# A change to a kernel

A Trainium2 kernel in Tile. Each change is traced through the code before it is run; then its result is given, and at the end why.

## The inputs

From the reference program:

~~~python
D_MODEL = 1024
BATCH = 1
SEQ = 1024
DEPTH = 1
HEAD_DIM = 64
RWKV_WIDTH = D_MODEL // 2
RWKV_HEADS = RWKV_WIDTH // HEAD_DIM
DECAY_LORA = 64
ICLR_LORA = 64
RWKV_GN_EPS = 64e-5
NSA_WIDTH = D_MODEL // 4
NSA_HEADS = NSA_WIDTH // HEAD_DIM
N_BRANCH = 3
CMP_BLOCK = 32
CMP_STRIDE = 16
SEL_BLOCK = 64
SEL_TOPK = 16
WINDOW = 512
MEM_LEN = 256
MEM_WIDTH = D_MODEL // 4
MEM_HEADS = 4
MEM_HEAD_DIM = MEM_WIDTH // MEM_HEADS
MIX_WIDTH = RWKV_WIDTH + NSA_WIDTH + MEM_WIDTH
ROPE_THETA = 500000.0
ROPE_DIM = HEAD_DIM // 4
Q_BLOCK = 128
NORM_EPS = 1e-6
NEG_INF = -1e30
FORCE_SCORE = 1e4
RWKV_SIZES = (RWKV_WIDTH, RWKV_WIDTH, RWKV_WIDTH, RWKV_WIDTH, DECAY_LORA, ICLR_LORA)
NSA_SIZES = (NSA_WIDTH, NSA_WIDTH, NSA_HEADS * N_BRANCH) + (HEAD_DIM,) * 6
MEM_SIZES = (MEM_WIDTH, MEM_WIDTH)
RWKV_COLS = sum(RWKV_SIZES)
NSA_COLS = sum(NSA_SIZES)
MEM_COLS = sum(MEM_SIZES)
IN_COLS = RWKV_COLS + NSA_COLS + MEM_COLS
RET_WIDTH = D_MODEL // 2
RET_HEADS = 4
CONV_GROUPS = 8
def setup_inputs(seed=0):
    out = dict(first_inputs(seed))
    for name, value in second_inputs(seed + 1).items():
        if name != "x":
            out[name + "_2"] = value
    return out
def setup_inputs(seed=0):
    import zlib
    import numpy as np
    out = dict(_drawn_inputs(seed))
    spreads = {}
    factors = {'rwkv_w_up': 8.0,
     'rwkv_ln_b': 4.623,
     'nsa_gate_b': 3.035,
     'ret_gn_w_2': 4.198,
     'norm2_w_2': 2.793,
     'router_g_b_2': 5.733,
     'router_e_b_2': 7.725,
     'final_norm_w_2': 2.856}
    for name, (base, spread) in spreads.items():
        noise = np.random.default_rng([zlib.crc32(name.encode()), seed]).standard_normal(out[name].shape)
        drawn = base * np.exp(spread * noise) if base else spread * noise
        out[name] = jnp.asarray(drawn.astype(out[name].dtype))
    for name, factor in factors.items():
        out[name] = (out[name] * factor).astype(out[name].dtype)
    return out
~~~

## The kernel

This version passes the check below. Parts that the changes do not touch are left out, as marked.

~~~python
import math
from contextlib import ExitStack
import numpy as np
import concourse.bass as bass
import concourse.tile as tile
from concourse import mybir
F32 = mybir.dt.float32
F32R = mybir.dt.float32r
BF = mybir.dt.bfloat16
I32 = mybir.dt.int32
U32 = mybir.dt.uint32
AF = mybir.ActivationFunctionType
OP = mybir.AluOpType
AX = mybir.AxisListType
PSUM = bass.MemoryType.PSUM
T, D, P = 1024, 1024, 128
NT = T // P
KD = D // P
EPS = 1e-6
GN_EPS = 64e-5
NEG = -1e30
CS = 64
NCH = T // CS
HS = 4
NE = 64
CAP = 64
NOV = 32
NCOL = P
NOSLOT = 4096
DR = D + 16
GAMMA = [1.0 - 2.0 ** (-5.0 - h) for h in range(HS)]
def _rope(theta, half, n):
    inv = np.float32(theta) ** (-np.arange(half, dtype=np.float32) / np.float32(half))
    ang = np.arange(n, dtype=np.float32)[:, None] * inv.astype(np.float32)[None, :]
    return np.cos(ang).astype(np.float32), np.sin(ang).astype(np.float32)
# ... lines 36 to 78 left out
_GROUPS = (("causal", "edge", "causalT", "edgeT", "before", "ones"), ("ncos", "nsin", "tcos", "tsin", "tcaus", "gam"),
           ("iota", "slotv"))
_C = _constants()
_late = [k for g in _GROUPS for k in g]
_C = {**{k: v for k, v in _C.items() if k not in _late}, **{k: _C[k] for k in _late}}
_COFF = {}
# ... lines 85 to 88 left out
_GOFF = [_COFF[g[0]][0] for g in _GROUPS] + [_n]
CST = np.ascontiguousarray(np.concatenate(list(_C.values()), 1).astype(np.float32))
def body(tc, a, out, stop=None, dbg=None):
# ... lines 92 to 95 left out
    def pool(name, bufs, space=None, stack=None, **kw):
        if space is not None:
            kw["space"] = space
        if space is not bass.MemoryType.DRAM:
            kw["reuse_waits"] = "tile"
        return (stack or top).enter_context(tc.tile_pool(name=name, bufs=bufs, **kw))
# ... lines 102 to 104 left out
    def banks(stack, name, **tags):
        cur["pool"], cur["tags"] = pool(name, 1, PSUM, stack), tags
    def ps_tile(tag, name):
        n, b = cur["tags"][tag]
        return cur["pool"].tile([P, 512 * n], F32, tag=tag, bufs=b, name=name)
    def PS2(name):
        return ps_tile("p2", name)
    def P1(name):
        return ps_tile("p1", name)
    def Q1(name):
        return ps_tile("q1", name)
# ... lines 116 to 121 left out
    at = pool("at", 1, stack=s2, side="right")
    x0 = rw.tile([P, 3, D], F32, tag="E", name="x0")
    x0 = [x0[:, i] for i in range(3)] + [rw.tile([P, D], F32, tag="GT", name="x3")]
    cst = const.tile([P, _GOFF[0]], F32, name="cst")
# ... lines 126 to 128 left out
    def K(name):
        o, n = _COFF[name]
        return cst[:, o:o + n]
    def late(name):
        o, n = _COFF[name]
        return a["cst"][:, o:o + n]
    ident = K("ident")
    i64 = K("i64")
    maskb = const.tile([P, _GOFF[1] - _GOFF[0]], BF, name="maskb")
    causb, edgeb, causTb, edgeTb, beforeb, onesb = [maskb[:, x * P:(x + 1) * P] for x in range(6)]
    mhalf = const.tile([P, 64], F32, name="mhalf")
    nc.vector.memset(mhalf, -0.5)
    warm = const.tile([P, 1], F32, name="warm")
    nc.scalar.activation(warm, mhalf[:, 0:1], AF.Tanh)
    vec = const.tile([P, 224], F32, name="vec")
    nvec = [0]
    def vcol(n):
        nvec[0] += n
        return vec[:, nvec[0] - n:nvec[0]]
    def cols(src, n, eng=None):
        t = vcol(n)
        (eng or nc.gpsimd).dma_start(t, bass.AP(tensor=src.tensor, offset=src.offset, ap=[[1, P], [P, n]]),
                                     allow_slow_non_contiguous=True)
        return t
    def rsqrt(out_, in_, mul, add, tmp=None):
        n = 1
        for d in in_.shape[1:]:
            n *= d
        nc.vector.tensor_scalar(out_, in_, mul, add, op0=OP.mult, op1=OP.add)
        e = mhalf[0:in_.shape[0], :n]
        if len(in_.shape) > 2:
            e = e.rearrange("p (a b) -> p a b", a=in_.shape[1])
        nc.gpsimd.tensor_tensor(out_, out_, e, op=OP.pow)
    H2 = T // 2
    TH = NT // 2
    lohi = (slice(0, 64), slice(64, 128))
    ring = {"J": ["pj"], "V": ["v"]}
    turn = {"J": 0, "V": 0}
    def ring_tile(kind, name):
        turn[kind] += 1
        return ps_tile(ring[kind][turn[kind] % len(ring[kind])], name)
    def J1(name):
        return ring_tile("J", name)
    def V1(name):
        return ring_tile("V", name)
    def R1(name):
        return ps_tile("r", name)
    def S1(name):
        return ps_tile("s", name)
    def O1(name):
        return ps_tile("o", name)
    def load_w(src, parts, k0=0, kk=KD):
# ... lines 181 to 183 left out
        for h in range(2):
            hi, lo = [wp.tile([P, KD * P // 2], F32R, tag="w" + m, name="w" + m, bufs=4)[:, :g * n]
                      .rearrange("p (k n) -> p k n", k=g) for m in ("hi", "lo")]
            raw = wp.tile([P, KD * P // 2], F32, tag="wraw", name="wraw", bufs=4)[:, :g * n].rearrange("p (k n) -> p k n", k=g)
# ... lines 188 to 196 left out
    def row_rs(wk, xt, **kw):
        ss = wk.tile([P, 1], F32, tag="nss", name="nss", bufs=2)
        junk = wk.tile([P, D], BF, **{**dict(tag="junk", name="junk", bufs=1), **kw})
        nc.scalar.activation(junk, xt, AF.Square, accum_out=ss)
        rs = wk.tile([P, 1], F32, tag="nrs", name="nrs", bufs=2)
        rsqrt(rs, ss, 1.0 / D, EPS)
        return rs
    def row_gain(wk, name, src, bufs=1):
        t = wk.tile([P, D], F32, name=name, bufs=bufs)
        nc.sync.dma_start(t, bass.AP(tensor=src.tensor, offset=src.offset, ap=[[0, P], [1, D]]))
        return t
    def to_T(rows, hi, lo, gcol, t0=0):
        n = len(rows) * P
        t = slice(t0, t0 + n)
        for k in range(KD):
            pt = J1("ptr")
            for i, r in enumerate(rows):
                nc.tensor.transpose(pt[:, i * P:(i + 1) * P], r[:, k * P:(k + 1) * P], ident)
            nc.scalar.activation(hi[:, k, t], pt[:, 0:n], AF.Copy, scale=gcol[:, k:k + 1])
            nc.vector.scalar_tensor_tensor(lo[:, k, t], pt[:, 0:n], gcol[:, k:k + 1], hi[:, k, t].bitcast(F32),
                                           op0=OP.mult, op1=OP.subtract)
    first = []
    def proj(src, parts, hT=None):
        hT = hT or hTs
        n = sum(w for _, w in parts)
        ps = J1("pcm")
        for k, (wh, wl) in enumerate(first.pop() if first else load_w(src, parts)):
            for j, (w, h) in enumerate(((wh, hT[0]), (wh, hT[1]), (wl, hT[0]))):
                nc.tensor.matmul(ps[0:n], w, h[:, k], start=(k == 0 and j == 0), stop=(k == KD - 1 and j == 2))
        return ps[0:n]
# ... lines 227 to 232 left out
    def h_tiles(n=H2):
        return [hp.tile([P, KD, n], F32R, tag=f"h{m}", name=f"hT{m}") for m in "hl"]
    gcin = cols(a["norm_in_g"], KD, nc.scalar)
    memk = res.tile([P, 2, 256], F32, name="memk")
    memv = res.tile([P, 2, 256], F32, name="memv")
    def norm_row(xt):
        nc.vector.tensor_scalar(xt, xt, row_rs(wk1, xt, tag="put", bufs=3), None, op0=OP.mult)
    def norm_in(src, n, gcol, hi, lo):
        for i in range(0, n, 2):
            rows = []
            for j in range(i, i + 2):
                xt = wk1.tile([P, D], F32, tag="xr", name="xr", bufs=2)
                nc.sync.dma_start(xt, src[j * P:(j + 1) * P, :])
                norm_row(xt)
                rows.append(xt)
            to_T(rows, hi, lo, gcol, i * P)
            yield 4
# ... lines 250 to 258 left out
    identb = const.tile([P, P], BF, name="identb")
    nc.vector.tensor_copy(identb, ident)
    mu = cols(a["rwkv_mu"], 17, nc.sync)
    omu = const.tile([P, 17], F32, name="omu")
# ... lines 263 to 271 left out
    hka = const.tile([P, 4], F32, name="hka")
    oka = const.tile([P, 4], F32, name="oka")
    PCa = const.tile([P, 4, NCH], F32, name="PCa")
    edge = const.tile([P, 17], F32, name="edge")
    d_AR = dram.tile([NCH, P, 4, 2, CS], F32, name="d_AR")
    d_BK = dram.tile([NT, P, 4, 2, P], F32, name="d_BK")
    d_VA = dram.tile([NCH, 2, CS, 2, 4, CS], F32, name="d_VA")
    d_gb = dram.tile([NT, P, 2, 4, P], F32, name="d_gb")
    d_y = dram.tile([KD, P, T], F32, name="d_y")
    ch = lambda z: z.rearrange("p (c t) -> p c t", t=CS)
    by_tile = lambda z: z.rearrange("p (n t) -> p n t", t=P)
    def tmp1(name, n=H2, bufs=1, tag=None):
        return wk1.tile([P, n], F32, tag=tag or name, name=name, bufs=bufs)
    def put():
        return tmp1("put", bufs=3)
    def mixed(H, c0, j, t):
        ps = proj(w_in, [(c0, P)])
        m = mu[:, j:j + 1]
        nc.scalar.activation(t, ps, AF.Copy, scale=omu[:, j:j + 1])
        nc.vector.scalar_tensor_tensor(t[:, 1:], ps[:, 0:H2 - 1], m, t[:, 1:], op0=OP.mult, op1=OP.add)
        if H:
            nc.vector.scalar_tensor_tensor(t[:, 0:1], edge[:, j:j + 1], m, t[:, 0:1], op0=OP.mult, op1=OP.add)
        else:
            nc.vector.tensor_copy(edge[:, j:j + 1], ps[:, H2 - 1:H2])
        return t
    def by_token(H, p, x, src):
        pt = V1("pvt")
        for i in range(TH):
            nc.tensor.transpose(pt[:, i * P:(i + 1) * P], src[:, i * P:(i + 1) * P], ident)
        s = put()
        nc.scalar.activation(s, pt, AF.Copy)
        for c in range(2):
            for h in range(2):
                nc.sync.dma_start(d_VA[8 * H + c:8 * H + 8:2, h, :, x, p].rearrange("n t v -> t n v"),
                                  s[lohi[c]].rearrange("t (n h v) -> t n h v", n=TH, h=2)[:, :, h])
    def derive(H, p, lora, tw, rest):
        ts = slice(TH * H, TH * H + TH)
        pc_ = slice(p * P, (p + 1) * P)
        tiles = [slice(i * P, (i + 1) * P) for i in range(TH)]
        up = wk1.tile([P, 2, P], F32, tag="up", name="lup", bufs=2)
# ... lines 312 to 326 left out
        Pw = wk1.tile([P, 8, CS + 1], F32, tag="Pw", name="Pw")
# ... lines 328 to 343 left out
        ri = wk1.tile([P, 8], F32, tag="ri", name="ri")
# ... lines 345 to 383 left out
        def bonus():
            pbn = V1("pbn")
            nc.tensor.matmul(pbn, K("hsum"), r, start=True, stop=True)
            o = put()
            nc.vector.tensor_tensor(o, pbn, v, op=OP.mult)
            nc.sync.dma_start(d_gb[ts, :, 1, p].rearrange("n q t -> q n t"), by_tile(o))
        rest.append(bonus)
    def rwkv_proj(H):
        lora = mixed(H, 2048, 16, tmp1("lora"))
        tw = wk1.tile([65, H2], F32, tag="tw", name="tw")
        nc.vector.memset(tw[64:65], 1.0)
        nc.scalar.activation(tw[0:64], lora[0:64], AF.Tanh)
        yield 5
        rest = []
        for p in range(4):
            yield from derive(H, p, lora, tw, rest)
        rest.pop()()
    N0 = 2176
    M0 = N0 + 908
    ksT = res.tile([P, T], F32R, name="ksT")
    kwT = res.tile([P, T], F32R, name="kwT")
    vsw = res.tile([P, NT, 2, P], F32R, name="vsw")
    gl = res.tile([P, NT, 12], F32, name="gl")
    kcv = res.tile([P, 16 + H2], F32, name="kcv")
    cact = res.tile([P, 64], F32, name="cact")
    kcT, vcm = [[res.tile([P, 64], F32, name=f"{n}{H}") for H in range(2)] for n in ("kcT", "vcm")]
# ... lines 410 to 419 left out
    d_q = dram.tile([NT, P, 4, P], F32, name="d_q")
    d_qn = dram.tile([NT, P, 2, P], F32, name="d_qn")
    d_mq = dram.tile([NT, P, 2, P], F32, name="d_mq")
    d_gate = dram.tile([NT, P, 4, P], F32, name="d_gate")
    def compress(H):
# ... lines 425 to 434 left out
        for g in range(4):
            cw1 = wp.tile([P, KD * P // 2], F32, tag="wraw", name="cw1", bufs=4).rearrange("p (j o) -> p j o", j=8)
# ... lines 437 to 444 left out
        cth = wk1.tile([P, 32], F32, tag="cth", name="cth")
# ... lines 446 to 448 left out
        cw2 = wk1.tile([P, 2, 64], F32, tag="cw2", name="cw2")
# ... lines 450 to 464 left out
    def att_proj(H):
# ... lines 466 to 471 left out
        rope = wk1.tile([P, 2, H2], F32, tag="xr", name="rope", bufs=2)
        for x, n in enumerate(("ncos", "nsin")):
            nc.sync.dma_start(rope[:, x], late(n)[:, cs])
        def turned(src, eng):
            xs, xc = put(), tmp1("xc", tag="kn")
            eng.tensor_tensor(xs, src, rope[:, 1], op=OP.mult)
            eng.tensor_tensor(xc, src, rope[:, 0], op=OP.mult)
            yield 6
            pd = V1("pd")
            nc.tensor.matmul(pd, K("rot"), xs, start=True, stop=True)
            nc.vector.tensor_tensor(xc, pd, xc, op=OP.add)
            return xc
# ... lines 484 to 553 left out
    d_n = dram.tile([2, 4, 8, 4, 32, 32], F32, name="d_n")
    d_t = dram.tile([2, 2, 4, 8, 4, 32, 32], F32, name="d_t")
    AR = rw.tile([P, 2, 4, 3, CS], F32, name="AR")
    TT = rw.tile([P, 2, 4, CS], F32, name="TT")
# ... lines 558 to 560 left out
    def rtile(tag, shape, bufs=1, name=None):
        return rw.tile([P] + shape, F32, tag=tag, name=name or tag, bufs=bufs)
    def inverse(H):
        ts = slice(TH * H, TH * H + TH)
        for p in range(4):
            AB = rtile("BK", [2, H2], name="AB")
# ... lines 567 to 574 left out
            N = rtile("UV", [8, CS], name="N")
# ... lines 576 to 598 left out
    def rwkv_tile(i):
        H, c0 = i // TH, 2 * (i % TH)
        PC = [(p, c) for c in range(2) for p in range(4)]
# ... lines 602 to 604 left out
        BK = rtile("BK", [4, 2, P])
        nc.sync.dma_start(BK, d_BK[i])
        UV = rtile("UV", [2, 2, 4, CS])
# ... lines 608 to 620 left out
        E = rtile("E", [4, 2, 2, 192])
# ... lines 622 to 660 left out
        GT = rtile("GT", [8, P])
        for g in range(2):
# ... lines 663 to 668 left out
            W = rtile("W", [4, 64])
# ... lines 670 to 682 left out
        py = R1("pY")
# ... lines 684 to 705 left out
        Y = rtile("Y", [4 * P])
# ... lines 707 to 740 left out
    one16 = const.tile([16, P], F32R, name="one16")
    nc.vector.tensor_scalar(one16, ident[0:16], 0.0, 1.0, op0=OP.mult, op1=OP.add)
    def finish_heads(i, o, x):
        sqh = at.tile([P, 4, 64], F32, tag="sqh", name="sqh")
        nc.vector.tensor_tensor(sqh, o, o, op=OP.mult)
        st = at.tile([P, 4], F32, tag="st", name="st", bufs=2)
        nc.vector.tensor_reduce(st, sqh, axis=AX.X, op=OP.add)
        rsqrt(st, st, 4.0 / 64, 4 * EPS)
        sg = at.tile([P, 2, P], F32, tag="sg", name="sg", bufs=2)
# ... lines 750 to 760 left out
    def mem_tile(i):
        mq = at.tile([P, 2, P], F32, tag="qn", name="mq")
        nc.sync.dma_start(mq, d_mq[i])
        nm = at.tile([P, 4], F32, tag="nm", name="nm", bufs=2)
        dn = at.tile([P, 4], F32, tag="dn", name="dn", bufs=2)
        prs = []
        for e in range(2):
# ... lines 768 to 772 left out
            pr = at.tile([P, 2, 256], F32, tag="acc", name="prm", bufs=3)
# ... lines 774 to 779 left out
        for e in range(2):
# ... lines 781 to 784 left out
            pT = at.tile([P, 4, P], F32R, tag="pl", name="pTm", bufs=2).bitcast(F32)
# ... lines 786 to 794 left out
        o = at.tile([P, 4, 64], F32, tag="o", name="om", bufs=2)
# ... lines 796 to 799 left out
    def nsa_tile(i):
        H = i // TH
        qd = at.tile([P, 4 * P], F32, tag="acc", name="qd", bufs=3)
        nc.sync.dma_start(qd, d_q[i].rearrange("q h t -> q (h t)"))
        qn = at.tile([P, 2, P], F32, tag="qn", name="qn")
        nc.sync.dma_start(qn, d_qn[i])
        qh = at.tile([P, 4 * P], F32R, tag="qh", name="qh")
        nc.scalar.activation(qh, qd, AF.Copy)
        ql = at.tile([P, 4 * P], F32R, tag="ql", name="ql")
        nc.vector.tensor_sub(ql, qd, qh.bitcast(F32))
        den = at.tile([P, 4, 3], F32, tag="den", name="den", bufs=2)
        b0 = max(0, i - 4)
        sc = at.tile([P, 4, 64], F32, tag="sc", name="sc")
# ... lines 813 to 819 left out
        mc = at.tile([P, 4], F32, tag="mc", name="mc")
# ... lines 821 to 829 left out
        pcT = at.tile([P, 2, P], F32, tag="sqh", name="pcT")
        nc.scalar.activation(pcT, pt[:, 0:256].rearrange("p (c t) -> p c t", c=2), AF.Copy)
        yield 0.5
        o = at.tile([P, 4, 64], F32, tag="o", name="on", bufs=2)
# ... lines 834 to 838 left out
        def weight(br, d):
            nc.vector.tensor_scalar(den[:, :, br], d, 1e-30, None, op0=OP.max)
            nc.vector.reciprocal(den[:, :, br], den[:, :, br])
            nc.vector.tensor_tensor(den[:, :, br], den[:, :, br], gl[:, i].rearrange("p (h b) -> p h b", b=3)[:, :, br],
                                    op=OP.mult)
            return den[:, :, br:br + 1].to_broadcast([P, 4, 64])
        nc.vector.tensor_tensor(o, o, weight(0, den[:, :, 0]), op=OP.mult)
        yield 0.5
        mx = at.tile([P, 2, 4, 2], F32, tag="mx", name="mx")
        sm = at.tile([P, 2, 4, 2], F32, tag="sm", name="sm")
        for br, kT in enumerate((ksT, kwT)):
# ... lines 850 to 869 left out
            if len(cut) > 2:
                m, mb = at.tile([P, 4], F32, tag="mc", name="m"), mx[:, br]
                nc.vector.tensor_tensor(m, mb[:, :, 0], mb[:, :, 1], op=OP.min)
                nc.vector.tensor_tensor(mb, m[:, :, None].to_broadcast([P, 4, 2]), mb, op=OP.subtract)
                nc.scalar.activation(mb, mb, AF.Exp)
                nc.vector.tensor_tensor(sm[:, br], sm[:, br], mb, op=OP.mult)
                nc.vector.tensor_tensor(sm[:, br, :, 0], sm[:, br, :, 0], sm[:, br, :, 1], op=OP.add)
                nc.vector.tensor_copy(mb[:, :, 0], m)
        mm = at.tile([P, 2, 8], F32R, tag="mm", name="mm")
# ... lines 879 to 885 left out
        nms = at.tile([16, P], F32, tag="qn", name="nms")
        nc.vector.tensor_copy(nms, pt[0:16, 0:P])
        yield 0.204
        for br, kT in enumerate((ksT, kwT)):
            s0 = b0 if br else 0
            nmb = at.tile([16, 4, P], F32R, tag="nmb", name="nmb")
            nc.vector.tensor_tensor(nmb, nms[:, None, :].to_broadcast([16, 4, P]),
                                    nsel[:, br, :, None].to_broadcast([16, 4, P]), op=OP.mult)
            po = O1("poT")
            def with_v(b, ph, pl):
                for p_ in (ph, pl):
                    nc.tensor.matmul(po, vsw[:, b, br], p_, start=(b == s0 and p_ is ph), stop=(b == i and p_ is pl))
            ready = None
            for b in range(s0, i + 1):
                ps = S1("pS")
                blk = kT[:, b * P:(b + 1) * P]
                mask = causTb if b == i else edgeTb if br == 1 and b == i - 4 else None
                nc.tensor.matmul(ps, blk, qh, start=True, stop=False)
                nc.tensor.matmul(ps, blk, ql, start=False, stop=False)
# ... lines 905 to 908 left out
                ph = at.tile([P, 4 * P], F32R, tag="ph", name="ph", bufs=2)
                nc.scalar.activation(ph, ps, AF.Exp)
                pl, pf = at.tile([P, 4 * P], F32R, tag="pl", name="pl", bufs=2), at.tile([P, 4 * P], F32, tag="acc", name="pf", bufs=3)
# ... lines 912 to 921 left out
            oS = at.tile([P, 4 * P], F32R, tag="pl", name="oS", bufs=2).bitcast(F32)
# ... lines 923 to 929 left out
            t = at.tile([P, 4, 64], F32, tag="sqh", name="ob")
# ... lines 931 to 934 left out
    def recur(H):
        yield from inverse(H)
        for i in range(TH * H, TH * H + TH):
            yield from rwkv_tile(i)
        yield from ends.pop()
    def attend(H):
        for i in range(TH * H, TH * H + TH):
            yield from mem_tile(i)
            yield from nsa_tile(i)
    d_x1 = dram.tile([NT, P, D], F32, name="d_x1")
    d_y2 = dram.tile([KD, P, T], F32, name="d_y2")
    d_x2 = dram.tile([T, DR], F32, name="d_x2")
    w_in2 = a["w_in_2"][0]
    keep = const
    Sst = keep.tile([P, HS, P], F32, name="Sst")
    hist = keep.tile([P, 4, 2], F32, name="hist")
    rcon = keep.tile([P, _GOFF[3] - _GOFF[2]], F32, name="rcon")
    nc.gpsimd.dma_start(rcon, a["cst"][:, _GOFF[2]:_GOFF[3]])
    rc = {k: rcon[:, _COFF[k][0] - _GOFF[2]:_COFF[k][0] - _GOFF[2] + _COFF[k][1]] for k in _GROUPS[2]}
    ex = keep.tile([P, NT, 2], F32, name="ex")
    rank = keep.tile([P, NT, 2], F32, name="rank")
    cnt = [keep.tile([P, NE], F32, name=f"cnt{H}") for H in range(2)]
    idx0 = keep.tile([P, NE // 2], F32, name="idx0")
    idx2 = keep.tile([P, NE // 2], I32, name="idx2")
    idxt = keep.tile([P, NE // 2], I32, name="idxt")
    ovr2 = keep.tile([CAP, NOV], I32, name="ovr2")
    ovrt = keep.tile([CAP, NOV], I32, name="ovrt")
    eov = keep.tile([1, NOV + 1], I32, name="eov")
# ... lines 963 to 974 left out
    def out_proj(wk, H, wsrc, ysrc, rsrc, order, then=None):
        cs = slice(H2 * H, H2 * H + H2)
        rows = [wk.tile([P, D], F32, tag="rr", name="rr", bufs=4) for _ in range(TH)]
        def parts(g):
            ys = []
            for k in range(2):
                yh, yl = [wk.tile([P, H2], F32R, tag=f"y{m}", name=f"y{m}", bufs=4) for m in "hl"]
                yr = wp.tile([P, H2], F32, tag="wraw", name="yr", bufs=4)
                nc.sync.dma_start(yr, ysrc[2 * g + k, :, cs])
                nc.scalar.activation(yh, yr, AF.Copy)
                nc.vector.tensor_sub(yl, yr, yh.bitcast(F32))
                ys.append((yh, yl))
            return ys
# ... lines 988 to 1013 left out
    def close_first(H, wk, wg=None):
        gf = row_gain(wg or wk, "g", a["norm_final_g"])
        rows = yield from out_proj(wk, H, a["w_out"][0], d_y, lambda i: a["x"][0, i * P:(i + 1) * P, :], (2, 3, 0, 1))
        for i, rr in enumerate(rows):
            n = TH * H + i
            nc.vector.scalar_tensor_tensor(rr, rr, row_rs(wk, rr), gf, op0=OP.mult, op1=OP.mult)
            nc.sync.dma_start(d_x1[n], rr)
            if "x1" in dbg:
                nc.sync.dma_start(dbg["x1"][n * P:(n + 1) * P], rr)
            nc.scalar.activation(rr, rr, AF.Copy, scale=row_rs(wk, rr))
        return rows
    proj_ = proj
    def turn_rows(rows):
        h2 = h_tiles()
        to_T(rows, *h2, gc1)
        return h2
    def second_mixer(H, h2):
        proj = lambda src, parts: proj_(src, parts, h2)
        ts, cs = slice(TH * H, TH * H + TH), slice(H2 * H, H2 * H + H2)
        with ExitStack() as st:
            wk = pool("wkE", 1, stack=st)
            def tmp(name, bufs=1, tag=None):
                return wk.tile([P, H2], F32, tag=tag or name, name=name, bufs=bufs)
            rope = wk.tile([P, 2, H2], F32, name="rope2")
# ... lines 1038 to 1040 left out
            tcaus = wk.tile([P, P], F32, name="tcaus")
            nc.sync.dma_start(tcaus, late("tcaus"))
            def turned(h, x, gam):
                ps = proj(w_in2, [(512 * x + h * P, P)])
                xs, xc = tmp("xs", 2), tmp(f"qk{x}", 2)
                nc.vector.tensor_tensor(xc, ps, rope[:, 0], op=OP.mult)
                for o, r in zip(lohi, lohi[::-1]):
                    nc.vector.tensor_tensor(xs[o], ps[r], rope[r, 1], op=OP.mult)
                nc.gpsimd.tensor_tensor(xc, xs, xc, op=OP.add)
                nc.gpsimd.tensor_tensor(by_tile(xc), by_tile(xc), gam[:, x, None, :].to_broadcast([P, TH, P]),
                                        op=OP.mult)
                return xc
            def by_token(src, name):
                pt = V1("pbt")
                for n in range(TH):
                    nc.tensor.transpose(pt[:, n * P:(n + 1) * P], src[:, n * P:(n + 1) * P], ident)
                t = tmp(name, 2)
                nc.scalar.activation(t, pt, AF.Copy)
                return t
            def retention(h):
                gam = wk.tile([P, 2, P], F32, tag="gam", name="gam", bufs=2)
                nc.sync.dma_start(gam, gamd[:, :, h])
                qT = turned(h, 0, gam)
                yield 6
                kT = turned(h, 1, gam)
                yield 6
                v = tmp("xs", 2)
# ... lines 1068 to 1077 left out
            def drive(g):
                behind = rest.pop() if rest else iter(())
                for c in g:
                    yield c
                    yield next(behind, 0)
                for c in behind:
                    yield c
            def retain(h, qT, kT, kt, vt, sg):
# ... lines 1086 to 1097 left out
                for n, t in enumerate(tl):
# ... lines 1099 to 1101 left out
                    if (H, n) == (1, TH - 1):
                        break
                    dst = St[:, tl[n + 1]] if n + 1 < TH else Sst[:, h]
                    if first:
                        nc.vector.tensor_scalar(dst, pv[:, t], g128, None, op0=OP.mult)
                    else:
                        nc.vector.tensor_tensor(dst, pv[:, t], St[:, t], op=OP.add)
                        nc.vector.tensor_scalar(dst, dst, g128, None, op0=OP.mult)
# ... lines 1110 to 1116 left out
                bs = wk.tile([P, TH, 6], F32, tag="bs", name="bs", bufs=2)
                mv = wk.tile([P, TH, 2], F32, tag="mv", name="mv", bufs=2)
# ... lines 1119 to 1121 left out
                rs = wk.tile([P, TH], F32, tag="rs", name="rs", bufs=2)
                rsqrt(rs, mv[:, :, 1], 4.0, 4 * EPS)
                rt = tmp("sT", 1)
                for n, t in enumerate(tl):
                    nc.vector.tensor_scalar(rt[:, t], po[:, t], mv[:, n, 0:1], rs[:, n:n + 1], op0=OP.subtract,
                                            op1=OP.mult)
                yield 2
# ... lines 1129 to 1134 left out
            def conv(c):
                u, acc = tmp("cu", 2, "xs"), tmp("ca", 2, "kt")
                cu = wk.tile([P, H2 + 2], F32, tag="cc", name="cc")
                nc.scalar.activation(u, proj(w_in2, [(3072 + c * P, P)]), AF.Copy)
                yield 5
                if H:
                    nc.vector.tensor_copy(cu[:, 0:2], hist[:, c])
                else:
                    nc.vector.memset(cu[:, 0:2], 0.0)
                nc.vector.tensor_tensor(cu[:, 2:], proj(w_in2, [(2560 + c * P, P)]), u, op=OP.mult)
# ... lines 1145 to 1157 left out
    def router(wk, H):
        ts = slice(TH * H, TH * H + TH)
        n8, n2, n1, m64 = [P, TH, 8], [P, TH, 2], [P, TH], [P, 2, 2, NE]
        def tmp(shape, name, dt=F32):
            return wkR.tile(shape, dt, name=name)
        L, rs = tmp([P, TH, 72], "L"), tmp(n1, "rs4")
        m8, ix, oh, es, m8e, ixe = [tmp(n8, n, U32 if n[0] == "i" else F32) for n in ("m8", "ix", "oh", "es", "m8e", "ixe")]
        gs = tmp(n1, "gs")
        Ms = tmp([P, TH, NE], "Msb", BF)
        work = wkR.tile([P, D], F32, tag="g", name="work")
        Mall = work[:, 0:512].rearrange("p (t c e) -> p t c e", t=TH, c=2)
        O = work[:, 512:768].rearrange("p (t c e) -> p t c e", t=2, c=2)
        rk = work[:, 768:1024].rearrange("p (t c e) -> p t c e", t=2, c=2)
        sel, earlier = tmp([P, 2, 8, 8], "sel"), tmp([P, 2, NE], "earlier")
        Vall = tmp([P, TH, 2, NE], "Vall")
        pi = O1("pidx")
        gl8 = L[:, :, 0:8]
        def tile_(i, rr, c):
# ... lines 1176 to 1178 left out
            tT = wk.tile([P, 4, P], F32, tag="tT", name="tT", bufs=2)
            for k in range(4):
                nc.scalar.activation(tT[:, k], pt[:, k * P:(k + 1) * P], AF.Copy, scale=gc2[:, 4 * c + k:4 * c + k + 1])
            if c:
                junk = wk.tile([P, D], BF, tag="junk", name="junk")
# ... lines 1184 to 1213 left out
            M, V = Mall[:, q], Vall[:, q]
# ... lines 1215 to 1233 left out
            nc.vector.tensor_reduce(rank[:, n], rk, axis=AX.X, op=OP.add)
            nc.vector.tensor_tensor(O, iota[:, None, None, 0:CAP].to_broadcast(m64), rank[:, n, :, None].to_broadcast(m64),
                                    op=OP.is_equal)
            if i == TH - 1:
                if H:
                    nc.vector.tensor_tensor(cnt[1], pk[:, 2 * NE:3 * NE], cnt[0], op=OP.add)
                else:
                    nc.vector.tensor_copy(cnt[0], pk[:, 2 * NE:3 * NE])
            yield
# ... lines 1243 to 1247 left out
        def last():
            if H == 0:
                nc.vector.tensor_scalar(idx0, pi[:, 0:NE // 2], float(NOSLOT), None, op0=OP.add)
            else:
                nc.vector.tensor_tensor(idx2, pi[:, 0:NE // 2], idx0, op=OP.add)
                nc.vector.tensor_scalar(idxt, idx2, 1, None, op0=OP.arith_shift_right)
            pe_ = tmp(n8, "pe")
            nc.vector.tensor_tensor(pe_, gl8, m8[:, :, 0:1].to_broadcast(n8), op=OP.subtract)
            nc.scalar.activation(pe_, pe_, AF.Exp)
            pg, se, st = tmp(n1, "pg"), tmp(n1, "se"), tmp(n1, "st2")
            nc.vector.tensor_reduce(pg, pe_, axis=AX.X, op=OP.add)
            nc.vector.reciprocal(pg, pg)
            nc.vector.tensor_tensor(pe_, m8e, m8e[:, :, 0:1].to_broadcast(n8), op=OP.subtract)
            nc.scalar.activation(pe_, pe_, AF.Exp)
            nc.vector.tensor_reduce(se, pe_, axis=AX.X, op=OP.add)
# ... lines 1263 to 1268 left out
            G = tmp(n2, "G")
# ... lines 1270 to 1272 left out
            nc.vector.tensor_copy(w[:, :, 1], G[:, :, 0])
            nc.vector.tensor_tensor(w[:, :, 2], G[:, :, 1], G[:, :, 0], op=OP.subtract)
            with nc.allow_non_contiguous_dma(reason="a few words per row"):
                nc.scalar.dma_start(d_x2[H2 * H:H2 * H + H2, D:].rearrange("(n p) o -> p n o", p=P), w)
            rsw[0] = w[:, 0, 2:3]
        return tile_, last
    def overflow():
        if True:
            scr, rings, used = mk.tile([P, D], F32, tag="xT", name="scr"), {}, [0]
            def tmp(shape, name, dt=F32, bufs=1):
                w = int(np.prod(shape[1:]))
                ring = rings.setdefault(name, [])
                if len(ring) < bufs:
# ... lines 1286 to 1291 left out
                    ring.append(t)
                else:
                    ring.append(ring.pop(0))
                return ring[-1]
# ... lines 1296 to 1307 left out
            xb = tmp([P, NE], "xb")
            nc.vector.tensor_tensor(xb, inc, x0, op=OP.subtract)
            yield
            ef = tmp([1, NOV + 1], "ef")
# ... lines 1312 to 1343 left out
            for n in range(NT):
                O, Cm = tmp([P, 2, CAP], "mv"), tmp([P, 2, NOV], "Cv")
                so, sc = [P, 2, CAP], [P, 2, NOV]
                nc.vector.tensor_tensor(O, iota[:, None, 0:CAP].to_broadcast(so), sf[:, n, :, None].to_broadcast(so),
                                        op=OP.is_equal)
                nc.vector.tensor_tensor(Cm, iota[:, None, 0:NOV].to_broadcast(sc), col[:, n, :, None].to_broadcast(sc),
                                        op=OP.is_equal)
                nc.vector.tensor_tensor(Cm, Cm, slotv[:, n, :, None].to_broadcast(sc), op=OP.mult)
                for c in range(2):
                    nc.tensor.matmul(pi[0:CAP, 0:NOV], O[:, c], Cm[:, c], start=(n + c == 0), stop=(n == NT - 1 and c == 1))
            nc.vector.tensor_scalar(ovr2, pi[0:CAP, 0:NOV], float(NOSLOT), None, op0=OP.add)
            nc.vector.tensor_scalar(ovrt, ovr2, 1, None, op0=OP.arith_shift_right)
    def close_second(H, behind=None):
        wk = wkX
        if H == 0:
            rwt[0] = wkR.tile([P, KD, 72], F32, name="rwt")
# ... lines 1360 to 1366 left out
        def step():
            for g in list(flow):
                if next(g, 1):
                    flow.remove(g)
        def then(*tile):
            step()
            if tile:
                i, rr, c = tile
                if c:
                    nc.sync.dma_start(d_x2[(TH * H + i) * P:(TH * H + i + 1) * P, 0:D], rr)
                flow.append(tile_(*tile))
            return 0.5
# ... lines 1379 to 1385 left out
    def weave(*streams, until=()):
        live = [[t0, n, g, rate] for n, (g, t0, rate) in enumerate(streams)]
        wait = set(until) or set(range(len(streams)))
        while wait:
            s = min(live, key=lambda z: z[:2])
            c = next(s[2], None)
            if c is None:
                live.remove(s)
                wait.discard(s[1])
            else:
                s[0] += c * s[3]
    def first_stage(H):
        if H:
            hTs[:] = h_tiles()
            yield from norm_in(a["x"][0, H2 * H:H2 * H + H2], TH, gcin, *hTs)
        yield from rwkv_proj(H)
    def chain(*gens):
        for g in gens:
            yield from g
    def narrow(g, J, V):
        ring.update(J=J, V=V)
        yield from g
    def third_stage(H):
        with ExitStack() as st:
            rows = yield from close_first(H, pool("wkD", 1, stack=st))
            h2 = turn_rows(rows)
        yield 6
        yield from second_mixer(H, h2)
# ... lines 1414 to 1426 left out
    wA = pool("wA", 1, stack=pm, side="right")
# ... lines 1428 to 1432 left out
    def keep_rows():
        got.append((yield from close_first(1, wkX, wkR)))
# ... lines 1435 to 1437 left out
    SLOTS = ["A"] * 3 + ["hh", "hl"] + ["B"] * 2 + ["C"] * 2 + (["A"] * 3 + ["B"] * 2 + ["C"] * 2) * (3 * NE // 7)
    FIRST = [(0, 0), (0, 1), (2, 0), (1, 0), (1, 1), (2, 1), (1, 2), (3, 0), (3, 1)]
    wB = {}
    npc = [0]
    def piece(slot):
        pl, tag, n = {"A": (wA, "mw", 3), "B": (wB.get("B"), "mw", 2), "C": (wB.get("C"), "mw", 2)}.get(slot, (hp, slot, 1))
        return pl.tile([P, 4096], F32, tag=tag, name="mw", bufs=n)
    def load_piece(e, j, after=None, t=None):
        src = a[("w_gate_2", "w_up_2", "w_down_2")[j]][0][e]
        if t is None:
            t = piece(SLOTS[npc[0]])
            npc[0] += 1
            if npc[0] <= 3:
                after = idx0
        if after is not None:
            nc.gpsimd.tensor_copy(t[:, 0:1], after[:, 0:1])
        nc.sync.dma_start(t, src.rearrange("(p k) n -> p (k n)", p=P))
        return t
    early = {FIRST[n]: load_piece(*FIRST[n]) for n in range(3)}
    def load_early():
        for n in FIRST[3:5]:
            early[n] = load_piece(*n)
            yield 1
    def load_more(rr):
        sw.close()
        for m in "CB":
            wB[m] = pool("w" + m, 1, stack=pm)
        for n in FIRST[5:8]:
            early[n] = load_piece(*n, after=rr[:, D - 1:] if n == FIRST[7] else None)
    weave((close_second(1, load_more), 0, 1), (load_early(), 15, 15))
    early[FIRST[8]] = load_piece(*FIRST[8], after=rsw[0])
# ... lines 1469 to 1472 left out
    mk = pool("mk", 1, stack=pm)
    xgs = [mk.tile([P, DR], F32, name=f"xg{j}") for j in range(2)]
    for t in xgs:
        nc.gpsimd.memset(t, 0.0)
    def turn_slots(xg, n, g=0):
        xT = (wkR if g % 2 else mk).tile([P, KD, n], F32, tag="g" if g % 2 else "xT", name="xT")
        yield xT
        for q in range(2):
            px = P1("pxT")
            for k in range(4):
                nc.tensor.transpose(px[:, k * n:(k + 1) * n], xg[0:n, 4 * q + k:D:KD], ident[0:n, 0:n])
            sl = slice(4 * q, 4 * q + 4)
            nc.vector.tensor_tensor(xT[:, sl], px[:, 0:4 * n].rearrange("p (k t) -> p k t", k=4),
                                    g28[:, sl, None].to_broadcast([P, 4, n]), op=OP.mult)
            yield
    def scales(xg, n, second):
        rq, gt = mk.tile([CAP, 2, 2], F32, tag="rq", name="rq", bufs=2), mk.tile([P, 2], F32, tag="gt", name="gt", bufs=2)
        for h in range(n // CAP):
            r = lohi[h]
            nc.vector.tensor_scalar(rq[:, 0, h:h + 1], xg[r, D:D + 1], 0.5, None, op0=OP.mult)
            nc.vector.scalar_tensor_tensor(rq[:, 1, h:h + 1], xg[r, D:D + 1], 0.5, xg[r, D:D + 1],
                                           op0=OP.mult, op1=OP.mult)
            for o in lohi:
                nc.vector.scalar_tensor_tensor(gt[o, h:h + 1], xg[r, D + 2:D + 3], second[r], xg[r, D + 1:D + 2],
                                               op0=OP.mult, op1=OP.add)
        return rq, gt
    def ffn_in(xT, rq, pieces, h, up):
        ph_ = Q1("pgu")
        for k in range(KD):
            for s in range(2):
                nc.tensor.matmul(ph_[lohi[s]], xT[:, k], pieces[s][:, k * 512:(k + 1) * 512],
                                 start=(k == 0), stop=(k == KD - 1))
        th = wkR.tile([CAP, 512], F32, tag=("rwt", "Vall")[h], name="mth")
        nc.scalar.activation(th, ph_[0:64], AF.Tanh, scale=rq[:, 0, h:h + 1])
        nc.vector.scalar_tensor_tensor(th, th, 1.0, ph_[0:64], op0=OP.add, op1=OP.mult)
        nc.vector.scalar_tensor_tensor(up[lohi[h]], th, rq[:, 1, h:h + 1], ph_[64:128], op0=OP.mult, op1=OP.mult)
    def up_tile():
        return mk.tile([P, 512], F32, tag="up", name="up")
    yos = []
    def turn_up(up, n=P, tag=None):
        phT = P1("phT")
        for k in range(4):
            nc.tensor.transpose(phT[:, k * n:(k + 1) * n], up[0:n, k:512:4], ident[0:n, 0:n])
        hT = (wkR if tag else mk).tile([P, 4, n], F32, tag=tag or "hT", name="hT")
        nc.scalar.copy(hT, phT[:, 0:4 * n].rearrange("p (k t) -> p k t", k=4))
        return hT
    def ffn_out(hT, piece, gt, b, h, last=False):
        py = [PS2("pyd")] * 2
        if last:
            py = [ps_tile("s2", "pyd")[:, 0:512] for _ in range(2)]
        for k in range(4):
            for s in range(2):
                nc.tensor.matmul(py[s][lohi[s]], hT[:, k, lohi[h]], piece[:, k * 1024 + s * 512:k * 1024 + s * 512 + 512],
                                 start=(k == 0), stop=(k == 3))
        if not yos:
            yo = mk.tile([P, 2, 2, D], F32R, tag="ten", name="yo")
            yos.extend(yo[:, j] for j in range(2))
        y = yos[b][lohi[h]]
        for s, o in enumerate(lohi):
            nc.scalar.activation(y[:, 0, 512 * s:512 * s + 512], py[s][o], AF.Copy, scale=gt[o, h:h + 1])
        for s, o in enumerate(lohi):
            nc.vector.scalar_tensor_tensor(y[:, 1, 512 * s:512 * s + 512], py[s][o], gt[o, h:h + 1],
                                           y[:, 0, 512 * s:512 * s + 512].bitcast(F32), op0=OP.mult, op1=OP.subtract)
    def onehot(w, sh, n=P):
        for i in range(w.shape[1]):
            nc.gpsimd.tensor_scalar(w[0:n, i], iota[0:n], sh[0:n, i:i + 1], None, op0=OP.is_equal)
        return w
    def spread_one(ps, w, yo, n=P, start=True):
        for s in range(2):
            cs = slice(512 * s, 512 * s + 512)
            for x in range(2):
                nc.tensor.matmul(ps[:, cs], w[0:n], yo[0:n, x, cs], start=(start and x == 0), stop=(x == 1))
    def spread(sh, yo, q, n=P):
        w = onehot(mk.tile([P, TH, P], F32R, tag="wt", name="wt", bufs=2), sh[:, TH * q:TH * q + TH], n)
        for i in range(TH):
            ps, x2 = ps_tile("s2", "psp"), x2s[TH * q + i]
            spread_one(ps, w[:, i], yo, n)
            nc.vector.tensor_tensor(x2, ps, x2, op=OP.add)
            yield
    def gather(xg, gidx):
        nc.gpsimd.indirect_dma_start(
            out=xg, out_offset=None, in_=d_x2[:, :],
            in_offset=bass.IndirectOffsetOnAxis(ap=gidx, axis=0), bounds_check=T - 1, oob_is_err=False)
    def tokens(idx, n, name, m):
        f = mk.tile([P, m], F32, name=name)
        nc.vector.tensor_copy(f[0:n], idx)
        sh = mk.tile([P, m, NT], F32, name=name + "s")
        nc.vector.tensor_tensor(sh[0:n], f[0:n, :, None].to_broadcast([n, m, NT]),
                                first[0:n, None, :].to_broadcast([n, m, NT]), op=OP.subtract)
        return f, sh
    def choice(o, f, idx):
        nc.vector.scalar_tensor_tensor(o, f, -2.0, idx, op0=OP.mult, op1=OP.add)
    NPAIR = NE // 2
    first = mk.tile([P, NT], F32, name="first")
    nc.vector.tensor_scalar(first, iota[:, 0:NT], float(P), None, op0=OP.mult)
    tf, tsh = tokens(idxt, P, "tf", NPAIR)
    second = mk.tile([P, NPAIR], F32, name="second")
    choice(second, tf, idx2)
    over = overflow()
    x2s = []
    def all_of(turn):
        xT = next(turn)
        for _ in turn:
            pass
        return xT
    def weights(e, js):
        return [early.pop((e, j)) if (e, j) in early else load_piece(e, j) for j in js]
    ready = {}
    def turned(g):
        turn = turn_slots(xgs[g % 2], P, g)
        xTs[g] = next(turn)
        return turn
    def enter(g):
        sc = scales(xgs[g % 2], P, second[:, g:g + 1])
        if g + 2 < NPAIR:
            gather(xgs[g % 2], idxt[:, g + 2:g + 3])
        up = up_tile()
        ffn_in(xTs[g][:, :, lohi[0]], sc[0], weights(2 * g, range(2)), 0, up)
        ready[g] = sc, up
    xTs = {}
    def pair(g):
        (rq, gt), up = ready.pop(g)
        todo = chain(*[spread(tsh[:, g - 1], yos[1 - g % 2], h) for h in range(2)]) if g else iter(())
        def some(n):
            for _ in range(n):
                next(todo, None)
        ffn_in(xTs.pop(g)[:, :, lohi[1]], rq, weights(2 * g + 1, range(2)), 1, up)
        some(2)
        hT = turn_up(up)
        enter(g + 1)
        if g == 0:
            for x in ("hh", "hl"):
                t = piece(x).rearrange("p (n d) -> p n d", n=4)
# ... lines 1606 to 1608 left out
                    x2s.append(t[:, i])
            for _ in over:
                pass
        turn = iter(())
        downs = [weights(2 * g + h, [2])[0] for h in range(2)]
        if g + 2 < NPAIR:
            turn = turned(g + 2)
        some(2)
        next(turn, None)
        ffn_out(hT, downs[0], gt, g % 2, 0)
        some(2)
        ffn_out(hT, downs[1], gt, g % 2, 1)
        some(2)
        next(turn, None)
        for _ in turn:
            pass
    def last_pair(g):
        (rq, gt), up = ready.pop(g)
        src = a["final_norm_w_2"]
        nc.sync.dma_start(gfin, bass.AP(tensor=src.tensor, offset=src.offset, ap=[[0, P], [1, D]]))
        todo = chain(*[spread(tsh[:, g - 1], yos[1 - g % 2], h) for h in range(2)])
        def some(n):
            for _ in range(n):
                next(todo, None)
        ins = weights(2 * g + 1, range(2))
        downs = [weights(2 * g + h, [2])[0] for h in range(2)]
        some(2)
        ffn_in(xTs.pop(g)[:, :, lohi[1]], rq, ins, 1, up)
        some(2)
        hT = turn_up(up)
        some(8)
        return [(hT, downs[h], gt, g % 2, h, h == 1) for h in range(2)]
    with tc.manual_schedule(engines={mybir.EngineType.Pool}):
        for g in range(2):
            gather(xgs[g], idxt[:, g:g + 1])
        early[0, 2] = load_piece(0, 2, xgs[0], mk.tile([P, 4096], F32, tag="ten", name="ten"))
        for g in range(2):
            for _ in turned(g):
                pass
        enter(0)
        for g in range(2):
            pair(g)
    gfin = xgs[1 - NPAIR % 2][:, 0:D]
    with tc.manual_schedule(engines={mybir.EngineType.PE, mybir.EngineType.DVE, mybir.EngineType.Pool}):
        for g in range(2, NPAIR - 1):
            pair(g)
        lastout = last_pair(NPAIR - 1)
        n_ov = nc.values_load(eov[0:1, NOV:NOV + 1], min_val=0, max_val=NOV)
        with tc.For_i(0, n_ov, 1) as j:
            ev = nc.values_load(eov[0:1, bass.ds(j, 1)], min_val=0, max_val=NE - 1)
            ic = mk.tile([CAP, 2], I32, tag="ic", name="ic")
            nc.vector.tensor_copy(ic[:, 0:1], ovrt[:, bass.ds(j, 1)])
            nc.vector.tensor_copy(ic[:, 1:2], ovr2[:, bass.ds(j, 1)])
            gather(xgs[NPAIR % 2][0:CAP], ic[:, 0:1])
            f, sh = tokens(ic[:, 0:1], CAP, "of", 1)
            c2 = mk.tile([P, 1], F32, name="c2")
            choice(c2[0:CAP], f[0:CAP], ic[:, 1:2])
            xT, (rq, gt) = all_of(turn_slots(xgs[NPAIR % 2], CAP)), scales(xgs[NPAIR % 2], CAP, c2)
            pieces = []
            for w in ("w_gate_2", "w_up_2", "w_down_2"):
                pieces.append(piece("A"))
                nc.sync.dma_start(pieces[-1], a[w][0][bass.ds(ev, 1)].rearrange("o (p k) n -> p (o k n)", p=P))
            b = NPAIR % 2
            up = up_tile()
            ffn_in(xT, rq, pieces, 0, up)
            ffn_out(turn_up(up, CAP, "Vall"), pieces[2], gt, b, 0)
            for q in range(2):
                for _ in spread(sh[:, 0], yos[b], q, CAP):
                    pass
        yo = yos[1 - NPAIR % 2]
        def final(i, x2):
            ps = ps_tile("s2", "psp")
            by_pe = i % 2 == 0
            if by_pe:
                for s in range(2):
                    nc.tensor.matmul(ps[:, 512 * s:512 * s + 512], ident, x2[:, 512 * s:512 * s + 512], start=True, stop=False)
            yield
            spread_one(ps, hot[:, i], yo, start=not by_pe)
            if not by_pe:
                nc.vector.tensor_tensor(x2, ps, x2, op=OP.add)
                ps = x2
            ss, rs = [mk.tile([P, 1], F32, tag=m, name=m, bufs=4) for m in ("nss", "nrs")]
            junk = mk.tile([P, D], BF, tag="wt", name="junk", bufs=2)
            nc.scalar.activation(junk, ps, AF.Square, accum_out=ss)
            nc.gpsimd.tensor_scalar(rs, ss, 1.0 / D, EPS, op0=OP.mult, op1=OP.add)
            nc.gpsimd.tensor_tensor(rs, rs, mhalf[:, 0:1], op=OP.pow)
            yield
            nc.vector.scalar_tensor_tensor(x2, ps, rs, gfin, op0=OP.mult, op1=OP.mult)
            nc.sync.dma_start(out[0, i * P:(i + 1) * P, :], x2)
            yield
        hot = onehot(wkR.tile([P, NT, P], F32R, tag="g", name="wt"), tsh[:, NPAIR - 1])
        for z in lastout:
            ffn_out(*z)
        pe.close()
        banks(pm, "psF", s2=(2, 4))
        fin = [final(i, x2) for i, x2 in enumerate(x2s)]
        for st in (0, 0, 1, 1, 2, 0, 2, 3, 1, 3, 4, 2, 4, 5, 3, 5, 6, 4, 6, 7, 5, 7, 6, 7):
            next(fin[st])
    pm.close()
    s3.close()
    top.close()
_INS = ['x', 'mem', 'norm_in_g', 'w_in', 'rwkv_mu', 'rwkv_w0', 'rwkv_w_up', 'rwkv_a0', 'rwkv_a_up', 'rwkv_k_k',
# ... lines 1711 to 1714 left out
def kernel(**inputs):
# ... lines 1716 to 1719 left out
    for name in _INS + ["cst"]:
        arr = CST if name == "cst" else np.ascontiguousarray(inputs[name])
        arrays[f"in_{name}_dram"] = arr
        args[name] = nc.dram_tensor(f"in_{name}_dram", arr.shape, mybir.dt.from_np(arr.dtype),
                                    kind="ExternalInput").ap()
    out = nc.dram_tensor("out_0_dram", (1, T, D), F32, kind="ExternalOutput").ap()
# ... lines 1726 to 1730 left out
~~~

## The check

Each version is built for the chip and then run in the instruction-level simulator with its race detector on. The run must end, and the outputs must be finite and agree with the reference within bounds. A version can fail by a data race, a semaphore race, a deadlock, NaN or inf, wrong values, a read of memory that it has not written, or a refusal by the build. The simulator fills memory that was never written with NaN and refuses most reads of bytes that still belong to an earlier tile. Tile gives a tile its slot at its first write; tiles of one tag take their slots in the order in which the code first writes them, while other ready work may be reordered; a deadlock over slots is found when the kernel is built. The race detector takes semaphore waits and drains, with what follows from them, as order. Queue order serves between TensorE's matmuls and transposes, except in the row-tile case below; on another engine it does not order a compute instruction's write after an earlier compute instruction's read, whatever the distance. It also counts as data races, when nothing orders them, two engines on one PSUM bank and 32-partition quadrant, reads included; two matmuls from different row tiles of one tiling mode into one bank and quadrant; and two Pool instructions in which different Q7 cores both read or both write the same 16 partitions, the cores being counted from each operand's start partition. A wait on an engine's compute instruction covers its earlier compute instructions. Most reads of SBUF or PSUM bytes last written under another tensor's name are refused, padding included.

## Change 1, to the kernel above

~~~diff
--- before.py
+++ after.py
@@ -1530,9 +1530,11 @@
         y = yos[b][lohi[h]]
         for s, o in enumerate(lohi):
             nc.scalar.activation(y[:, 0, 512 * s:512 * s + 512], py[s][o], AF.Copy, scale=gt[o, h:h + 1])
-        for s, o in enumerate(lohi):
-            nc.vector.scalar_tensor_tensor(y[:, 1, 512 * s:512 * s + 512], py[s][o], gt[o, h:h + 1],
-                                           y[:, 0, 512 * s:512 * s + 512].bitcast(F32), op0=OP.mult, op1=OP.subtract)
+        def low():
+            for s, o in enumerate(lohi):
+                nc.vector.scalar_tensor_tensor(y[:, 1, 512 * s:512 * s + 512], py[s][o], gt[o, h:h + 1],
+                                               y[:, 0, 512 * s:512 * s + 512].bitcast(F32), op0=OP.mult, op1=OP.subtract)
+        return low
     def onehot(w, sh, n=P):
         for i in range(w.shape[1]):
             nc.gpsimd.tensor_scalar(w[0:n, i], iota[0:n], sh[0:n, i:i + 1], None, op0=OP.is_equal)
@@ -1599,6 +1601,9 @@
         ffn_in(xTs.pop(g)[:, :, lohi[1]], rq, weights(2 * g + 1, range(2)), 1, up)
         some(2)
         hT = turn_up(up)
+        turn = turned(g + 2) if 0 < g < NPAIR - 2 else iter(())
+        next(turn, None)
+        some(1)
         enter(g + 1)
         if g == 0:
             for x in ("hh", "hl"):
@@ -1609,19 +1614,16 @@
                     x2s.append(t[:, i])
             for _ in over:
                 pass
-        turn = iter(())
+            turn = turned(2)
         downs = [weights(2 * g + h, [2])[0] for h in range(2)]
-        if g + 2 < NPAIR:
-            turn = turned(g + 2)
+        low = ffn_out(hT, downs[0], gt, g % 2, 0)
         some(2)
         next(turn, None)
-        ffn_out(hT, downs[0], gt, g % 2, 0)
-        some(2)
-        ffn_out(hT, downs[1], gt, g % 2, 1)
-        some(2)
-        next(turn, None)
+        some(3)
+        low()
         for _ in turn:
             pass
+        ffn_out(hT, downs[1], gt, g % 2, 1)()
     def last_pair(g):
         (rq, gt), up = ready.pop(g)
         src = a["final_norm_w_2"]
@@ -1671,7 +1673,7 @@
             b = NPAIR % 2
             up = up_tile()
             ffn_in(xT, rq, pieces, 0, up)
-            ffn_out(turn_up(up, CAP, "Vall"), pieces[2], gt, b, 0)
+            ffn_out(turn_up(up, CAP, "Vall"), pieces[2], gt, b, 0)()
             for q in range(2):
                 for _ in spread(sh[:, 0], yos[b], q, CAP):
                     pass
@@ -1698,7 +1700,7 @@
             yield
         hot = onehot(wkR.tile([P, NT, P], F32R, tag="g", name="wt"), tsh[:, NPAIR - 1])
         for z in lastout:
-            ffn_out(*z)
+            ffn_out(*z)()
         pe.close()
         banks(pm, "psF", s2=(2, 4))
         fin = [final(i, x2) for i, x2 in enumerate(x2s)]
~~~

### Trace

1. Hunks in order.
   - `ffn_out`: the two DVE writes of `y[:, 1, ...]` go into a closure `low`, which is returned. It touches the PSUM tag `p2` (or `s2` when `last`), `gt`, and the `yo` tile (tag `ten`).
   - `pair`, first part: `turned(g + 2)` and its first half come before `enter(g + 1)` for 0 < g < 30, followed by `some(1)`. This touches tags `xT`/`g`, `p1`, `s2`, and `xgs`.
   - `pair`, second part: `turned(2)` moves inside `if g == 0`. `ffn_out` for half 0 precedes two spreads, a turn step and three spreads, then `low()`, the rest of the turn, and `ffn_out(...1)()`.
   - The overflow loop and the last loop call the returned closure at once.

2. Is every low half written? There are four callers of `ffn_out`. In `pair`, h=0 ends with `low()` and h=1 with `()`. The loop has `...gt, b, 0)()` and lastout has `ffn_out(*z)()`. No caller is left without the second call, so `y[:, 1]` is complete before any spread reads it.

3. What does the closure see when it runs late? `py`, `y`, `gt` and `h` are locals of that one `ffn_out` call, and `s, o` are bound by its own loop. The second `ffn_out` of the pair has separate locals. Each call to `low` refers to half 0's PSUM tile and to `yos[b][0:64]`.

4. Does `gt` survive until `low()`? Tag `gt` has bufs=2. Pair g uses gt(g), and `enter(g + 1)` takes the other slot for gt(g+1). The next allocation, gt(g+2), is made in pair g+1, after `low()`. Both slots are therefore occupied by live tiles and none is taken early.

5. Can the held `p2` bank block anything? Its buffer count stands in omitted lines (1469 to 1472); one buffer is assumed, as the worst case. Between the h=0 matmuls and `low()`, the code allocates `s2` tiles for five spreads and one `p1` tile. The next `PS2("pyd")` comes in `ffn_out(...1)`, written after `low()`.
   - PE order: down(0), spread×2, pxT, spread×3, down(1).
   - DVE order: x2 add×2, pxT multiply, x2 add×3, low, then low(1).
   - Down(1) waits for low, low waits for ACT's `y[:, 0]`, and ACT waits for down(0). Each wait points backwards in code. Of the DVE work after down(0), the spreads need only adds written before `low()`. That order contains no cycle.

6. PSUM conflicts on the held bank: ACT reads `py[0:64]` and `py[64:128]`, and DVE reads the same ranges later. DVE also needs ACT's `y[:, 0]`, which is a true dependency. DVE s=0 next to ACT s=1 lies in different quadrants, and the PSUM page of the Trainium skill measures different quadrants of one bank as clean. Any same-bank pair of two engines within a tensor is in any case ordered by the generated semaphores. PE writes no part of this tile after down(0).

7. Spread counts. `todo` is two spreads of 4 yields, so 8 steps. Before: 2+2+2+2. After: 2+1+2+3 = 8. Each step performs its add before yielding, so the eighth call finishes the work. For g=0 `todo` is empty and `next(todo, None)` is harmless. The spreads read `yos[1 - g % 2]` while pair g writes `yos[g % 2]`, and pair g+1 overwrites the former only after all eight steps.

8. Turn counts. The generator yields `xT`, then after q=0, then after q=1.
   - g=0: the early `turn` is empty. `turned(2)` consumes the first yield, the middle `next` does q=0, and `for _ in turn` does q=1.
   - g=1: `turned(3)`, `next` gives q=0, the middle `next` gives q=1, and the loop ends the generator.
   - g=29: `turned(31)` goes the same way, since 29 < 30.
   - g=30: empty, as before, where g+2 < 32 failed.
   - All of xTs[2..31] are therefore filled.

9. Is the xT slot free and its source present at the earlier point? At g=1, xTs[3] takes wkR tag `g`, last held by xTs[1]. Its final read is `ffn_in(xTs.pop(g)...)`, written before `turned`. At g=2 the tag is mk `xT`, held by xTs[2], which has likewise just been read. The source `xgs[g % 2]` was filled by the gather in `enter(g)` during pair g-1: for g=1, `enter(1)` gathers idxt column 3 into xgs[1]. The read of the gathered rows has its producer ahead of it and is guarded by a semaphore.

10. Does `enter(g + 1)` now destroy something half read? It gathers g+3 into `xgs[(g + 1) % 2]`, while the unfinished q=1 transposes read `xgs[g % 2]`. These are different tiles. It reads xTs[g+1], which pair g-1 completed before its h=1 `ffn_out`. Its `th` uses tag `rwt` and its `up` reuses a slot whose old tile `turn_up` has already read.

11. In pair 0, `overflow` puts `scr` in mk tag `xT`. The generator body runs only at `for _ in over`, and `turned(2)` follows it in the same branch. The order is xTs[0], scr, xTs[2], as before. Most of `overflow`, of `pair`'s x2s loads and of the bank table is left out, but the diff does not alter those lines.

12. Tag `ten`: the (0,2) weights sit there, read by the down(0) matmuls. `yo` is first written by ACT after those matmuls, inside `ffn_out`. `low` only writes into the same `yo`. That chain is intact.

13. `p1` tag: `phT` is drained by `nc.scalar.copy` before `pxT` q=0 in code, and `pxT` is drained by DVE. With one buffer, PE waits on ACT's copy, which depends only on earlier PE work. Pool's order stays gather, then the second `onehot`; `wt` has two buffers. The weight loads keep their order: (2g+1; 0,1), (2g+2; 0,1), down 2g, down 2g+1. PE consumes them in that order too.

14. Arithmetic is unchanged: the same operands and the same accumulation order of spreads into each x2 row. Nothing new is allocated, so space stays equal. `last` keeps its two `s2` tiles, with each closure called before the next `ffn_out`.

15. Weighing: the riskiest new access is the late read of `py` and `gt` in `low()`, closed by `low()` standing before `ffn_out(hT, downs[1], gt, g % 2, 1)()` and by bufs=2 on `gt`. Second is the early `turned(g + 2)`, closed by the `xTs.pop(g)` read above it. No fault was found; the forecast is a pass, with some doubt left for the unseen bank table and scheduling in pairs 0 and 1.

Verdict before the run: it passes the check (chance of passing: 90 in 100).

### Result

The version passed the check. It also gave the right result on a Trainium2 chip.

## Why change 1 passed

A near version deadlocked:

~~~text
DeadlockException: Deadlock detected!
Tile scr_14747 (needed by I-14748, InstTensorScalarPtr from kernel.py::1297) is waiting for a slot of tag 'xT' of pool 'mk' (bufs=1); all of that tag's slots are held by xT_14695.
Tile pgu_15068 (needed by I-15069, InstMatmult from kernel.py::1503) is waiting for a slot of tag 'q1' of pool 'psM' (bufs=1); all of that tag's slots are held by pgu_14969.
Tile mw_15142 (needed by I-15143, InstDMACopy from kernel.py::1454) is waiting for a slot of tag 'mw' (without tag= or offset=, a tile's tag is its name) of pool 'wA' (bufs=3); all of that tag's slots are held by mw_14965, mw_14967, mw_14990.
[cut]
~~~

From that version to this one:

~~~diff
--- before.py
+++ after.py
@@ -1602,5 +1602,5 @@
         some(2)
         hT = turn_up(up)
-        turn = turned(g + 2) if g + 2 < NPAIR else iter(())
+        turn = turned(g + 2) if 0 < g < NPAIR - 2 else iter(())
         next(turn, None)
         some(1)
@@ -1615,4 +1615,5 @@
             for _ in over:
                 pass
+            turn = turned(2)
         downs = [weights(2 * g + h, [2])[0] for h in range(2)]
         low = ffn_out(hT, downs[0], gt, g % 2, 0)
~~~

`turn_slots(xg, n, g)` puts an even g's tile under tag `xT` of pool `mk`, made by `pool("mk", 1, stack=pm)`: one slot. `overflow()` takes its `scr` tile under the same tag, and its body runs only at `for _ in over`, inside `pair(0)`.

Here `0 < g < NPAIR - 2` makes the early `turn` empty for g=0, and `turn = turned(2)` stands after that loop. First writes therefore run xTs[0], `scr`, xTs[2]. xTs[0]'s last reader, the `ffn_in` at the top of `pair(0)`, is already behind, and `scr` is finished before xTs[2] is written.

The near version took the early branch at g=0, and its `next(turn, None)` wrote half of xTs[2] first. That tile is read by `enter(2)` and `pair(2)`, both written after the overflow code. `scr_14747` then waits for the slot held by `xT_14695`. The waits on `pgu` and `mw` are likely followers; the message does not give the links. The deciding rule is the checker's: tiles of one tag are first written in code order, and a slot waits for its holder's readers.

For g from 1 to 29, `turned(g + 2)` follows the last read of xTs[g], so the early turn is safe there.

The trace in hindsight. The forecast was right. Step 11 decided it: "The order is xTs[0], scr, xTs[2]", with step 9 covering the later pairs. Recounts agree: 2+1+2+3 = 8 spread steps, five of them between the first down projection and `low()`, and early turns for g = 1 to 29. Step 15 ranked the late `low()` reads first and left out the `scr` slot, the place where the near version broke. Step 5 assumed one `p2` buffer from left-out lines, and step 11 noted that most of `overflow` is not printed. The result settles the doubt about the bank table and the scheduling in pairs 0 and 1: the build found no deadlock, and the chip run gave the right result.

To carry over. When a tile's first write moves earlier in a pipelined loop, list every user of its tag in first-write order, generator bodies included, and check for a one-slot tag that the earlier holder's last reader is written before the next user's first write, in the first trip above all.
